# A change to a kernel

A Trainium2 kernel in Tile. Each change is traced through the code before it is run; then its result is given, and at the end why.

## The inputs

From the reference program:

~~~python
D_MODEL = 1024
BATCH = 1
SEQ = 256
DEPTH = 1
N_MEM = 256
SC_WIDTH = D_MODEL
SC_KERNEL = 3
CF_WIDTH = D_MODEL
CF_KERNEL = 31
XA_HEADS = 4
XA_HEAD_DIM = D_MODEL // XA_HEADS
PEER_HEADS = 8
PEER_NKEYS = 128
PEER_TOPK = 16
PEER_QDIM = 256
PEER_HALF = PEER_QDIM // 2
PEER_EXPERTS = PEER_NKEYS * PEER_NKEYS
PEER_CHUNK = 128
IN_COLS = 3 * SC_WIDTH + 2 * CF_WIDTH + 2 * D_MODEL
EPS = 1e-6
N_HEADS_A = 8
N_KV_A = 2
HEAD_DIM_A = 64
WINDOW = 128
BLOCK = 128
N_HEADS_B = 8
QK_NOPE = 64
QK_ROPE = 32
V_DIM_B = 64
Q_LORA = 256
KV_LORA = 128
ROPE_THETA = 10000.0
D_FF = 4 * D_MODEL
WIDTH_A = N_HEADS_A * HEAD_DIM_A
WIDTH_B = N_HEADS_B * V_DIM_B
KV_WIDTH_A = N_KV_A * HEAD_DIM_A
Q_HEAD_B = QK_NOPE + QK_ROPE
KV_HEAD_B = QK_NOPE + V_DIM_B
SPLITS = (D_MODEL, D_MODEL, WIDTH_A, KV_WIDTH_A, KV_WIDTH_A, Q_LORA, KV_LORA, QK_ROPE)
D_IN = int(sum(SPLITS))
SPLIT_IDX = tuple(int(i) for i in np.cumsum(SPLITS)[:-1])
_drawn_inputs = setup_inputs
def setup_inputs(seed=0):
    out = dict(first_inputs(seed))
    for name, value in second_inputs(seed + 1).items():
        if name != "x":
            out[name + "_2"] = value
    return out
def setup_inputs(seed=0):
    import zlib
    import numpy as np
    out = dict(_drawn_inputs(seed))
    spreads = {}
    factors = {'cf_b_pw1': 2.769,
     'cf_ln_g': 2.745,
     'cf_ln_b': 2.704,
     'norm_xa_g': 5.932,
     'norm_mem_g': 4.809,
     'q_a_norm_2': 7.439,
     'kv_a_norm_2': 4.657,
     'post_norm_mix_2': 3.743,
     'pre_norm_mlp_2': 12.825,
     'post_norm_mlp_2': 16.539,
     'sinks_2': 5.993}
    for name, (base, spread) in spreads.items():
        noise = np.random.default_rng([zlib.crc32(name.encode()), seed]).standard_normal(out[name].shape)
        drawn = base * np.exp(spread * noise) if base else spread * noise
        out[name] = __import__('jax').numpy.asarray(drawn.astype(out[name].dtype))
    for name, factor in factors.items():
        out[name] = (out[name] * factor).astype(out[name].dtype)
    return out
~~~

## The kernel

This version passes the check below. Parts that the changes do not touch are left out, as marked.

~~~python
from collections import deque
from contextlib import ExitStack
import numpy as np
import concourse.bass as bass
import concourse.tile as tile
from concourse import mybir
from concourse._compat import with_exitstack
import concourse._compat as _compat
def _quiet(msg, *args, **kwargs):
    kwargs.pop("level", None)
_compat.warn_once_per_call_stack = _quiet
_compat.log.warn_once_per_call_stack = _quiet
# ... lines 13 to 18 left out
OP = mybir.AluOpType
AX = mybir.AxisListType
PSUM = bass.MemoryType.PSUM
D = 1024
S = 256
KT = 8
EPS = 1e-6
# ... lines 26 to 37 left out
CC = {"ident": 0, "sel": 128, "mask": 256, "mdiag": 384, "iota": 640, "freq": 768, "sign": 769}
NCONST = 770
class Op:
    __slots__ = ("eng", "cost", "fn", "deps", "ev", "chain")
    def __init__(self, eng, cost, fn=None, deps=(), ev=None, chain=True):
        if fn is None:
            cost, fn = 0.0, cost
        self.eng, self.cost, self.fn, self.deps, self.ev, self.chain = eng, cost, fn, deps, ev, chain
# ... lines 46 to 50 left out
class Sched:
# ... lines 52 to 54 left out
        self.ev = {}
# ... lines 56 to 61 left out
    def est(self, co):
        op = co.op
        t = co.ready if op.chain else co.last
# ... lines 65 to 73 left out
        for eng, cost, bias in op.eng:
            st = max(t, self.vt[eng])
            if best is None or st + cost + bias < best[0]:
                best = (st + cost + bias, st, eng, cost)
        return best[1:]
    def emit(self, co, st, eng, cost):
# ... lines 80 to 84 left out
        self.vt[eng] = st + cost
        fin = st + cost + self.LAT
        if op.chain:
# ... lines 88 to 94 left out
    def pick(self, horizon):
        best = None
        for co in self.cos:
# ... lines 98 to 100 left out
            st, eng, cost = e
            if st >= horizon and not (eng == "pe" and st <= self.vt["pe"]):
                continue
            key = st + co.prio
            if best is None or key < best[0]:
                best = (key, co, st, eng, cost)
# ... lines 107 to 120 left out
        return max((self.ev[e] for e in evs), default=0.0)
# ... lines 122 to 140 left out
def c_dve(n, ap=0, fast=False):
    return 66 + n / (1.92 if fast else 0.96) + 60 * ap
def c_act(n, ap=0):
    return 93 + n / 1.2 + 93 * ap
# ... lines 145 to 149 left out
def tile_kernel(ctx, tc, A, out, dbg=None):
    nc = tc.nc
    V, ACT, POOL, PE, SP = nc.vector, nc.scalar, nc.gpsimd, nc.tensor, nc.sync
    ENG = {"dve": V, "pool": POOL, "act": ACT}
    sch = Sched()
    cpool = ctx.enter_context(tc.tile_pool(name="const", bufs=1))
# ... lines 156 to 165 left out
        mmlog.append(None)
        return mm.tile([128, 512], F32, tag="mm", name="mmb")
    def msb():
        return ms.tile([128, 512], F32, tag="ms", name="msb")
    def tt(o, a, b, op):
        return lambda e="dve": ENG[e].tensor_tensor(o, a, b, op=op)
    def act(o, a, f, **kw):
        return lambda e="act": ACT.activation(o, a, f, **kw)
    def either(n):
# ... lines 175 to 181 stand in the diff
    def vcol(name, j=0, w=1):
# ... lines 183 to 189 stand in the diff
    def keep_warm(n, deps):
        def f():
            wb = msb()
            for _ in range(n):
                PE.matmul(wb[:, 0:128], onesD, onesD, start=True, stop=True)
        sch.pe(214.0 * n, list(deps), f)
    units = []
    state = {"load": 0, "split": 0, "done": 0, "t": {}}
    def done(i):
# ... lines 199 to 201 left out
    def split_gen(u):
# ... lines 203 to 205 left out
        yield Op("act", c_act(1024), lambda: ACT.activation(h, w, AF.Copy), deps=u["wdep"], ev=("H", u["i"]))
        l = wpool.tile([128, 8, 128], FR, tag="wl", bufs=NL, name="wl")
        u["L"] = l
        yield Op((("pool", 2303.0, u.get("bias", -2000.0)), ("dve", c_dve(1024), 0.0)),
                 lambda e: ENG[e].tensor_tensor(l, w, h.bitcast(F32), op=OP.subtract), ev=("L", u["i"]))
    def split_halves(u):
# ... lines 212 to 215 left out
        for q in range(2):
            r = slice(4 * q, 4 * q + 4)
            yield Op("act", c_act(512), act(h[:, r], w[:, r], AF.Copy), deps=u["wdep"][q:] or u["wdep"], ev=("H", i, q))
        for q in range(2):
            r = slice(4 * q, 4 * q + 4)
            yield Op((("pool", c_pool(512), 0.0), ("dve", c_dve(512), 0.0)),
                     tt(l[:, r], w[:, r], h[:, r].bitcast(F32), OP.subtract), deps=[("H", i, q)], chain=False,
# ... lines 223 to 225 left out
    def ahead(i):
        while state["load"] < len(units) and state["load"] <= i + 3:
# ... lines 228 to 235 left out
            SP.dma_start(w, u["src"])
            st = max(sch.vt["sp"], sch.ev[lev(n - NW)] if n >= NW else 0.0)
            sch.vt["sp"] = st + 1400.0
            sch.ev[("W", n)] = st + 3400.0
# ... lines 240 to 251 left out
    def lin(u, mov, post, deps=(), M=128):
# ... lines 253 to 263 left out
    def blk(u, ks, deps, first, last, low=True, high=True):
        i, p = u["i"], u["p"]
        def f():
            n = 0
            todo = []
            for k in ks:
                xh, xl = u["mov"](k)
                if high:
                    todo += [(u["H"][:, k, :], xh), (u["H"][:, k, :], xl)]
            if low:
                for k in ks:
                    todo.append((u["L"][:, k, :], u["mov"](k)[0]))
            for a, b in todo:
                PE.matmul(p[:, :S], a, b, start=first and n == 0, stop=last and n == len(todo) - 1)
                n += 1
# ... lines 279 to 309 left out
        for k in range(nearly, 8):
            blk(u, [k], [kdeps(k)], False, k == 7)
            blk(v, [k], [kdeps(k)], False, k == 7)
        finish(u)
        finish(v)
    def sumsq_step(tmp_pool, acc, src, k, deps, ev, sq=None):
        if k == 0:
            yield Op("act", c_act(S), act(acc, src, AF.Square), deps=deps, ev=ev)
        else:
# ... lines 319 to 334 stand in the diff
    def hl_gain(H, L, src, g, n, hev, lev, deps=()):
        yield Op("act", c_act(n, 1), act(H, src, AF.Copy, scale=g), deps=deps, ev=hev)
        yield Op("dve", c_dve(n, 1),
# ... lines 338 to 344 stand in the diff
    x = P1.tile([128, 8, S], F32, name="x")
    mem = P1.tile([128, 8, S], F32, tag="m8", name="mem")
    e0 = [epool.tile([128, 8, S], FR, tag=t, name="e0" + t) for t in ("e0a", "e0b")]
    sqT = P1.tile([128, 8, S], F32, tag="gc", name="sqT")
    R0 = T1.tile([128, S], F32, tag="R", bufs=3, name="R0")
    def start():
        u = units[0]
        u["w"] = wpool.tile([128, 8, 128], F32, tag="w", bufs=NW, name="w")
        u["halves"], u["wdep"] = True, [("W", 0, 0), ("W", 0, 1)]
        SP.dma_start(x[:, 0:2], A["xT"][:, 0:2])
        SP.dma_start(u["w"][:, 0:4], u["src"][:, 0:4])
        SP.dma_start(u["w"][:, 4:8], u["src"][:, 4:8])
        for c in range(1, 4):
            SP.dma_start(x[:, 2 * c:2 * c + 2], A["xT"][:, 2 * c:2 * c + 2])
        for c in range(4):
            sch.ev["x", c] = 2900.0 + 750.0 * c + (1500.0 if c else 0.0)
        sch.ev["W", 0, 0], sch.ev["W", 0, 1] = 3650.0, 4400.0
        sch.vt["sp"] = 5200.0
        state["load"] = state["split"] = 1
# ... lines 364 to 369 stand in the diff
        sch.spawn(stat0(), ready=3000.0, prio=60.0)
        sch.spawn(later(), ready=50000.0)
    def later():
        yield Op("act", c_act(128), act(identr, ident, AF.Copy))
        yield Op("dve", c_dve(8), tt(g12, vcol("final_g", 0, 8), vcol("pre_mix", 0, 8), OP.mult))
    def prep0(k):
        g = vcol("norm_mix_g", k)
        yield Op((("act", c_act(S, 1), 0.0), ("dve", c_dve(S, 1, True), 0.0)),
                 lambda e: act(e0[0][:, k], x[:, k], AF.Copy, scale=g)() if e == "act" else
# ... lines 379 to 381 left out
    def pair_sumsq(src, deps):
        acc = sqT[:, 0:2]
        for c in range(4):
            t = sqT[:, 2 * c:2 * c + 2]
            y = src[:, 2 * c:2 * c + 2]
            yield Op((("act", c_act(512), 0.0), ("pool", c_pool(512), 0.0)), lambda e, t=t, y=y:
                     ACT.activation(t, y, AF.Square) if e == "act" else POOL.tensor_tensor(t, y, y, op=OP.mult),
                     deps=deps(c), chain=False)
# ... lines 390 to 394 left out
        yield from rstd(sqT[:, 0], R0, (), "R0")
    memHL = P1.tile([128, 2, 8, S], FR, tag="mHL", name="memHL")
    Rm = T1.tile([128, S], F32, tag="R", bufs=3, name="Rm")
    def stat_mem():
        yield from pair_sumsq(mem, lambda c: ())
        yield from rstd(sqT[:, 0], Rm, (), "Rm")
    def prep_mem(k):
        t = T1.tile([128, S], F32, tag="mt", bufs=2, name="mt")
        yield Op(either(S), tt(t, mem[:, k], Rm, OP.mult), deps=["Rm"])
# ... lines 404 to 410 stand in the diff
        if c < 3:
            return
        t = max(sch.vt["sp"], sch.vt["pe"]) + 3000.0
        sch.spawn(stat_mem(), ready=t, prio=400.0)
        def lane(ks):
            for k in ks:
                yield from prep_mem(k)
        for i in range(2):
            sch.spawn(lane(range(i, 8, 2)), ready=t, prio=400.0)
    def xg(k):
        return e0[0][:, k], e0[1][:, k]
    def mulR(p, R, dst, rdep, ev=None):
        return Op("dve", c_dve(S), tt(dst, p[:, :S], R, OP.mult), deps=[rdep], ev=ev)
    glu = P1.tile([128, 8, 30 + S], F32, name="glu")
    cc = P1.tile([128, 8, S], F32, name="cc")
    POOL.memset(glu[:, :, 0:30], 0.0)
# ... lines 427 to 438 left out
    def plain(p, dst, ev=None):
        return Op("act", c_act(S), act(dst, p[:, :S], AF.Copy), ev=ev)
# ... lines 441 to 446 left out
    def post_g(j):
        def g(p):
# ... lines 449 to 454 left out
            yield Op("act", c_act(S, 1), act(t, src, AF.Sigmoid, bias=vcol("b_pw1", 8 + j)))
# ... lines 456 to 469 left out
    def post_x(j):
        def g(p):
# ... lines 472 to 474 left out
            yield Op("pool", 40.0, lambda: POOL.memset(b[:, 0:2], 0.0))
# ... lines 476 to 491 left out
    def post_gate(key, j):
        def g(p):
            yield Op("act", c_act(S), act(gates[key][:, j], p[:, :S], AF.Sigmoid), ev=(key, j))
# ... lines 495 to 508 left out
    def layer_norm():
        acc = T1.tile([128, S], F32, tag="acc", name="accl")
        M0 = T1.tile([128, S], F32, tag="R", bufs=3, name="M0")
        Rl = T1.tile([128, S], F32, tag="R", bufs=3, name="Rl")
        ln["mu"], ln["R"] = M0, Rl
# ... lines 514 to 517 left out
        def f():
            b[0] = msb()
            PE.matmul(b[0][:, :S], onesD, acc, start=True, stop=True)
        yield Op("pe", 430.0, f)
        yield Op("act", c_act(S), lambda: ACT.activation(M0, b[0][:, :S], AF.Copy, scale=8.0 / 7.0), ev="M0")
        acc2 = T1.tile([128, S], F32, tag="acc", name="acc2")
        t7 = T1.tile([128, S], F32, tag="mt", bufs=2, name="t7")
        for j in range(8):
            t = t7 if j == 7 else T1.tile([128, S], F32, tag="cfa", bufs=3, name="cm")
            yield Op("dve" if j == 7 else either(S), *((c_dve(S),) if j == 7 else ()), tt(t, cc[:, j], M0, OP.subtract),
                     deps=[("cc", j)], chain=False, ev="t7" if j == 7 else None)
# ... lines 529 to 532 left out
        c = [None, None]
        def f1():
            c[0], c[1] = msb(), msb()
            PE.matmul(c[0][:, :S], onesD, t7, start=True, stop=True)
            PE.matmul(c[1][:, :S], onesD, acc2, start=True, stop=True)
        yield Op("pe", 860.0, f1)
        d2 = T1.tile([128, S], F32, tag="cfa", bufs=3, name="d2")
        yield Op("dve", c_dve(S), lambda: V.tensor_tensor(M0, M0, c[0][:, :S], op=OP.add), ev="mu")
        yield Op("act", c_act(S), lambda: ACT.activation(d2, c[0][:, :S], AF.Square), chain=False)
# ... lines 542 to 548 stand in the diff
        yield Op(either(S), lambda e="dve": ENG[e].tensor_tensor(cc[:, j], cc[:, j], ln["R"], op=OP.mult), deps=["Rl"])
        yield Op("act", c_act(S, 2), act(cc[:, j], cc[:, j], AF.Silu, scale=vcol("ln_g", j), bias=vcol("ln_b", j)))
        yield Op("act", c_act(S), act(cfHL[:, 0, j], cc[:, j], AF.Copy))
        yield Op("dve", c_dve(S), tt(cfHL[:, 1, j], cc[:, j], cfHL[:, 0, j].bitcast(F32), OP.subtract), ev=("cf", j))
    kHL = P1.tile([128, 2, 8, S], FR, name="kHL")
    vHL = P1.tile([128, 2, 2, D], FR, name="vHL")
    def mov_mem(k):
        return memHL[:, 0, k], memHL[:, 1, k]
    def post_k(n):
        def g(p):
            yield Op("act", c_act(S), act(kHL[:, 0, n], p[:, :S], AF.Copy))
# ... lines 560 to 562 left out
    def go_v(n):
        b = None
        for q in range(2):
# ... lines 566 to 573 left out
            def f(low):
                for m in range(2):
                    o = b[:, m * S:(m + 1) * S]
                    for k in range(4):
                        lh = memHL[:, 0, 4 * q + k, m * 128:(m + 1) * 128]
                        ll = memHL[:, 1, 4 * q + k, m * 128:(m + 1) * 128]
                        if not low:
                            PE.matmul(o, lh, wh[:, k], start=m == 0 and q == 0 and k == 0, stop=False,
                                      skip_group_check=True)
                            PE.matmul(o, ll, wh[:, k], start=False, stop=False, skip_group_check=True)
                        else:
                            PE.matmul(o, lh, wl[:, k], start=False, stop=q == 1 and k == 3, skip_group_check=True)
# ... lines 586 to 590 left out
    def post_v(n):
        def g(p):
# ... lines 593 to 595 left out
            yield Op("act", c_act(512), act(H, src, AF.Copy))
            yield Op("dve", c_dve(512), tt(L, src, H.bitcast(F32), OP.subtract), ev=("v", n))
        return g
    W = A
# ... lines 600 to 612 left out
    for i, (key, j) in enumerate(order2):
# ... lines 614 to 650 left out
    first = True
    sch.spawn(layer_norm(), prio=0.0)
    start()
    for key, j in order:
# ... lines 655 to 657 left out
        if first:
            go_k(u, lambda k: ("xg", k))
            first = False
        else:
            go(u)
    for i, (key, j) in enumerate(order2):
# ... lines 664 to 705 left out
    R1 = T1.tile([128, S], F32, tag="R", bufs=3, name="R1")
    def post_res(n, xt, H, L, gname, acc, ev, stat_ev, tmp, spill=None):
# ... lines 708 to 724 left out
    if dbg is not None and "x_mix" in dbg:
        sch.need([("s1", 7)])
        SP.dma_start(dbg["x_mix"], x)
# ... lines 728 to 736 left out
    def head_xa(h):
        b = {}
        def scores():
            p = b["s"] = msb()
            for t in range(2):
                n = 0
                for e in (2 * h, 2 * h + 1):
                    for a, c in ((0, 0), (0, 1), (1, 0)):
                        PE.matmul(p[:, t * S:(t + 1) * S], qHL[:, a, e, t * 128:(t + 1) * 128], kHL[:, c, e],
# ... lines 746 to 753 left out
        for t in range(2):
            yield Op("act", c_act(S, 2), lambda t=t: ACT.activation(
                pr[:, t], b["s"][:, t * S:(t + 1) * S], AF.Exp, scale=0.0625, bias=mx[:, 2 + t:3 + t],
                accum_out=mx[:, 4 + t:5 + t]))
        yield Op("dve", 80.0, lambda: V.reciprocal(mx[:, 6:8], mx[:, 4:6]))
# ... lines 759 to 761 left out
        def tr():
            p = b["t"] = msb()
            for m in range(2):
                for t in range(2):
                    PE.transpose(p[:, m * S + t * 128:m * S + (t + 1) * 128], pr[:, t, m * 128:(m + 1) * 128], ident)
        yield Op("pe", 4 * 215.0, tr)
        pT = pTs[:, h % 2]
        yield Op("act", c_act(512), lambda: ACT.activation(pT[:, 0], b["t"].rearrange("p (m t) -> p m t", m=2),
                                                           AF.Copy))
        yield Op("dve", c_dve(512), lambda: V.tensor_tensor(
            pT[:, 1], b["t"].rearrange("p (m t) -> p m t", m=2), pT[:, 0].bitcast(F32), op=OP.subtract))
        def ov():
            p = b["o"] = msb()
            for i in range(2):
                e = 2 * h + i
                n = 0
                for m in range(2):
                    for a, c in ((0, 0), (0, 1), (1, 0)):
                        PE.matmul(p[:, i * S:(i + 1) * S], vHL[:, a, m, e * 128:(e + 1) * 128], pT[:, c, m],
# ... lines 781 to 784 left out
        yield Op("act", c_act(512), lambda: ACT.activation(oA[:, 2 * h:2 * h + 2], src(), AF.Copy))
# ... lines 786 to 799 left out
    acc2 = cpool.tile([128, S], F32, name="accp")
    RpD = cpool.tile([128, 384], F32, name="RpD")
# ... lines 802 to 813 left out
    hT = cpool.tile([128, 2, S], F32, name="hT")
# ... lines 815 to 822 left out
    if dbg is not None and "p1" in dbg:
        SP.dma_start(dbg["p1"], x)
# ... lines 825 to 833 left out
    SP.dma_start(skF, A["subkeys"])
# ... lines 835 to 854 left out
    iota = cst[:, CC["iota"]:CC["iota"] + 128]
    def prep_sk():
        yield Op("act", c_act(256), act(skHL[:, 0], skF, AF.Copy))
# ... lines 858 to 860 left out
    def post_pq(n):
        h, q = divmod(n, 2)
        def g(p):
# ... lines 864 to 866 left out
            def f():
                if q == 0:
                    hb[h] = msb()
                b = hb[h]
                for t_ in range(2):
                    c0 = (t_ * 2 + q) * 128
                    for i, (a, c) in enumerate(((0, 0), (1, 0), (0, 1))):
                        PE.matmul(b[:, c0:c0 + 128], pqF[:, n, a, t_ * 128:(t_ + 1) * 128], skHL[:, c, q],
                                  start=i == 0, stop=i == 2)
            yield Op("pe", c_mm(128, 6), f, deps=["sk"])
            if q == 1:
                yield Op("act", c_act(512), lambda: ACT.activation(
                    scr[:, h * 512:(h + 1) * 512], hb[h], AF.Copy), ev=("sco", h))
        return g
    def top16(val, idx, src, tmp, n, ev=None, deps=()):
        yield Op("dve", c_dve(n), lambda: V.max(val[:, 0:8], src), deps=deps)
        yield Op("dve", c_dve(n), lambda: V.max_index(idx[:, 0:8], val[:, 0:8], src), chain=False)
        yield Op("dve", c_dve(n), lambda: V.match_replace(tmp, val[:, 0:8], src, LOW), chain=False)
        yield Op("dve", c_dve(n), lambda: V.max(val[:, 8:16], tmp))
        yield Op("dve", c_dve(n), lambda: V.max_index(idx[:, 8:16], val[:, 8:16], tmp), ev=ev)
    def topk_head(h):
        for t in range(2):
# ... lines 889 to 892 left out
            yield Op("dve", c_dve(256), lambda c=c, t=t: V.tensor_tensor(
                c.rearrange("p (a b) -> p a b", a=16), TS[:, t, h, 0][:, :, None].to_broadcast([128, 16, 16]),
                TS[:, t, h, 1][:, None, :].to_broadcast([128, 16, 16]), op=OP.add))
            yield from top16(FS[:, t, h], FP[:, t, h], c, cscr[t], 256, ev=("fin", h, t))
    def select(t):
        deps = [("fin", h, t) for h in range(8)]
        fs = FS[:, t]
        g3 = GF[:, t].rearrange("p (h r) -> p h r", h=8)
        yield Op("dve", c_dve(128), lambda: V.tensor_tensor(
            g3, fs, fs[:, :, 0:1].to_broadcast([128, 8, 16]), op=OP.subtract), deps=deps)
# ... lines 903 to 905 left out
        yield Op("dve", 130.0, lambda: V.reciprocal(sm, sm))
        yield Op("dve", c_dve(128), lambda: V.tensor_tensor(
            g3, g3, sm[:, :, None].to_broadcast([128, 8, 16]), op=OP.mult))
# ... lines 909 to 914 left out
        for q, (pos, dst) in enumerate(((AFi, IF), (BFi, JF))):
            for c in range(2):
                eq = EQ[c].rearrange("p (s r) -> p s r", r=16)
                eq4 = EQ[c].rearrange("p (h s r) -> p h s r", h=4, r=16)
                yield Op("dve", c_dve(1024), lambda eq=eq, pos=pos, c=c: V.tensor_tensor(
                    eq, pos[:, t, c * 64:(c + 1) * 64][:, :, None].to_broadcast([128, 64, 16]),
                    iota[:, None, 0:16].to_broadcast([128, 64, 16]), op=OP.is_equal))
                yield Op(either(1024), lambda e, eq4=eq4, c=c, q=q: ENG[e].tensor_tensor(
                    eq4, eq4, TIF[:, t, 4 * c:4 * c + 4, q][:, :, None, :].to_broadcast([128, 4, 16, 16]),
# ... lines 924 to 927 left out
        def f():
            b[0] = msb()
            for i, s in enumerate((IF, JF, GF)):
                PE.transpose(b[0][:, i * 128:(i + 1) * 128], s[:, t], ident)
        yield Op("pe", 3 * 215.0, f)
        cs = slice(t * 128, (t + 1) * 128)
        yield Op("act", c_act(128), lambda: ACT.activation(sel["i"][:, cs], b[0][:, 0:128], AF.Copy))
        yield Op("act", c_act(128), lambda: ACT.activation(sel["j"][:, cs], b[0][:, 128:256], AF.Copy))
        r = EQ[0][:, 0:128]
        yield Op("act", c_act(128), lambda: ACT.activation(sel[0][:, cs], b[0][:, 256:384], AF.Copy, scale=GS))
# ... lines 938 to 953 left out
    for i, key in enumerate(("i", "j", 0, 1)):
        sel[key] = sm_[:, i * S:(i + 1) * S]
    iotax = sm_[:, 5 * S:9 * S].rearrange("p (n t) -> p n t", t=8)
    def prep_iota():
        yield Op("dve", c_dve(1024), lambda: V.tensor_copy(iotax, iota[:, :, None].to_broadcast([128, 128, 8])),
# ... lines 959 to 969 left out
    def gbatch(hh, t0, pool):
# ... lines 971 to 976 left out
        bc = lambda v, n: v[:, None, sl].to_broadcast([128, n, 8])
# ... lines 978 to 985 left out
        def f():
            b[0] = pool()
            for t in range(8):
                for i in range(2):
                    PE.matmul(b[0][:, t * 64:(t + 1) * 64], ohJ[:, :, t], gI[i][:, :, t], start=i == 0, stop=i == 1)
# ... lines 991 to 1004 left out
    for n in range(128):
# ... lines 1006 to 1008 left out
        if n == 64:
            sch.need([("U", 62), ("sel", 0), ("sel", 1)])
            if dbg is not None and "scr" in dbg:
                SP.dma_start(dbg["scr"].rearrange("p a b -> p (a b)"), scr[:, 4608:6656])
# ... lines 1013 to 1018 left out
    if dbg is not None and "U1" in dbg:
        SP.dma_start(dbg["U1"], Ah[1][:, 40:48])
    sch.need([("Z", 0, t0) for t0 in range(0, 256, 8)])
    if dbg is not None and "Z0" in dbg:
        SP.dma_start(dbg["Z0"], Ah[0][:, 40:48])
# ... lines 1024 to 1031 left out
    def z_split(n):
        src = Ah[n // 64][:, n % 64]
        H, L = zs(n)
        deps = [("Z", n // 64, t0) for t0 in range(0, 256, 8)] if n >= 64 else ()
        yield Op("act", c_act(S), act(H, src, AF.Copy), deps=deps)
        yield Op("dve", c_dve(S), tt(L, src, H.bitcast(F32), OP.subtract), ev=("zz", n))
    def distances():
# ... lines 1039 to 1043 left out
        for i, (op, arg) in enumerate(((OP.arith_shift_right, 12), (OP.bitwise_and, 4095))):
# ... lines 1045 to 1056 left out
    def acc_unit(u, n, accs, opH, opL, deps, first, last):
        ahead(u["i"])
        sch.need([("H", u["i"])])
        def f(low):
            def h():
                for d in range(8):
                    o = accs[d // 2][:, (d % 2) * S:(d % 2 + 1) * S]
                    if not low:
                        PE.matmul(o, u["H"][:, d, :], opH, start=first and d % 2 == 0, stop=False,
                                  skip_group_check=True)
                        PE.matmul(o, u["H"][:, d, :], opL, start=False, stop=False, skip_group_check=True)
                    else:
                        PE.matmul(o, u["L"][:, d, :], opH, start=False, stop=last, skip_group_check=True)
            return h
# ... lines 1071 to 1076 left out
    pos_cols = bass.AP(tensor=A["pos"].tensor, offset=A["pos"].offset, ap=[[1, 128], [128, 2]])
    pos_rows = bass.AP(tensor=A["pos"].tensor, offset=A["pos"].offset, ap=[[0, 128], [1, S]])
# ... lines 1079 to 1088 left out
    def angles():
# ... lines 1090 to 1092 left out
        yield Op("dve", c_dve(S, 1), lambda: V.tensor_scalar(
            ang, ang, cst[:, CC["freq"]:CC["freq"] + 1], None, op0=OP.mult))
        for scale in (32768.0, 1.0):
            yield Op("dve", c_dve(S), lambda scale=scale: V.tensor_scalar(
                kk, ang, float(1.0 / (TWO_PI * scale)), None, op0=OP.mult))
            yield Op("dve", c_dve(S), lambda: V.tensor_scalar(kk, kk, MAGIC, None, op0=OP.add))
            yield Op("dve", c_dve(S), lambda: V.tensor_scalar(kk, kk, -MAGIC, None, op0=OP.add))
            for c in parts:
                yield Op("dve", c_dve(S), lambda c=c, scale=scale: V.scalar_tensor_tensor(
                    ang, kk, -c * scale, ang, op0=OP.mult, op1=OP.add))
# ... lines 1103 to 1107 left out
        yield Op("act", c_act(S, 1), act(sinT, ang, AF.Sin, scale=cst[:, CC["sign"]:CC["sign"] + 1]), ev="cos")
# ... lines 1109 to 1113 left out
    def acc_last(us, accs, ops, depsl, bank_done):
# ... lines 1115 to 1117 left out
        for b in range(4):
            def f(b=b):
                for u, (opH, opL) in zip(us, ops):
                    for d in (2 * b, 2 * b + 1):
                        o = accs[b][:, (d % 2) * S:(d % 2 + 1) * S]
                        for w, x in (("H", opH), ("H", opL), ("L", opH)):
                            PE.matmul(o, u[w][:, d, :], x, start=False, stop=u is us[-1] and w == "L",
                                      skip_group_check=True)
# ... lines 1126 to 1133 left out
    for n in range(128 - NLAST):
        if n in (8, 14, 20, 26):
            c = (n - 8) // 6
            SP.dma_start(xr[:, 2 * c:2 * c + 2], xd[:, 2 * c:2 * c + 2])
        if n == 72:
            angS[0] = epool.tile([128, 8, S], F32, tag="e0a", name="angS")
            SP.dma_start(angS[0][:, 0].bitcast(I32), pos_rows)
            SP.dma_start(angS[0][:, 4, 0:2].bitcast(I32), pos_cols)
# ... lines 1142 to 1166 left out
    def x1_squares(i):
        acc = (aS1, aS2)[i]
        for b in range(4):
            t = acc if b == 0 else T3.tile([128, 2, S], F32, tag="sg", bufs=3, name="sg")
            deps = [("x1", 2 * b), ("x1", 2 * b + 1)]
            if i == 0:
                yield Op("act", c_act(512), act(t, x1[:, 2 * b:2 * b + 2], AF.Square), deps=deps, chain=False)
            else:
                for q in range(2):
                    yield Op("act", c_act(S, 1), act(t[:, q], x1[:, 2 * b + q], AF.Square,
                                                     scale=vcol("final_g", 2 * b + q)), deps=deps, chain=False)
            if b:
                yield Op(either(512), tt(acc, acc, t, OP.add), ev=("aS", i, b))
    def x1_stats():
# ... lines 1181 to 1183 left out
        def f():
            b[0], b[1] = vacc[0], vacc[1]
            PE.matmul(b[0][:, :S], onesD, aS1[:, 0], start=True, stop=True)
            PE.matmul(b[1][:, :S], onesD, aS2[:, 0], start=True, stop=True)
        yield Op("pe", 860.0, f)
        yield Op("act", c_act(S), lambda: ACT.activation(RA, b[0][:, :S], AF.Identity, bias=epsc[:, 0:1]))
        yield Op("dve", c_dve(S), lambda: V.scalar_tensor_tensor(
            RR, RA, EPS, b[1][:, :S], op0=OP.mult, op1=OP.add))
        yield Op("act", 310.0, act(RR, RR, AF.Sqrt))
        yield Op("dve", 1670.0, lambda: V.reciprocal(RR, RR), ev="RR")
        yield Op("act", 310.0, act(RA, RA, AF.Sqrt))
        yield Op("dve", 1670.0, lambda: V.reciprocal(RA, RA), ev="RA")
# ... lines 1196 to 1205 left out
    if dbg is not None and "x1" in dbg:
        sch.need([("x1", 7)])
        SP.dma_start(dbg["x1"], x1)
    if dbg is not None and "xn" in dbg:
        sch.need([("xn", 7)])
        SP.dma_start(dbg["xn"], xn)
# ... lines 1212 to 1215 left out
    def setup3():
        yield Op("act", c_act(128), act(selr, cst[:, CC["sel"]:CC["sel"] + 128], AF.Copy))
        yield Op("act", c_act(128), act(mdr, cst[:, CC["mdiag"]:CC["mdiag"] + 128], AF.Copy), ev="mdr")
# ... lines 1219 to 1236 left out
    def clear():
        for t, ev in ((krM, "clr"), (kaM, "cla")):
            yield Op("pool", 1800.0, lambda t=t: POOL.memset(t.bitcast(F32), 0.0), ev=ev)
        for t, ev in zip(knM, ("cln0", "cln1")):
            for h in range(2):
                yield Op("pool", 900.0, lambda t=t, h=h: POOL.memset(t[:, 4 * h:4 * h + 4].bitcast(F32), 0.0),
# ... lines 1243 to 1248 left out
    def post_cq(i):
        def g(p):
# ... lines 1251 to 1254 left out
            if i == 1:
                yield from rstd(accq, Rq, [("sq", 1)], "Rq", scale=float(D // 256), bank=lambda: vacc[0])
# ... lines 1257 to 1259 left out
    def post_ckv(p):
# ... lines 1261 to 1264 left out
        yield from rstd(a, Rk, (), "Rk", scale=float(D // 128), bank=lambda: vacc[1])
        yield Op(either(S), tt(t, t, Rk, OP.mult))
        yield from hl_gain(ckHL[:, 0], ckHL[:, 1], t, vcol("kv_a_g"), S, None, "ckv")
    def post_kr(p):
# ... lines 1269 to 1271 left out
        yield Op(either(S), tt(t, t, csk, OP.mult), deps=["csk"])
        yield from hl(kk[:, 0], kk[:, 1], t, S, None, None)
        b = [None]
        def f():
            b[0] = vacc[2]
            for i in range(2):
                PE.matmul(b[0][:, :S], selr, kk[:, i], start=i == 0, stop=i == 1)
        yield Op("pe", c_mm(S, 2), f, deps=["mdr", ("qa", 0)])
        for q in range(4):
            r = slice(32 * q, 32 * q + 32)
            yield Op("act", c_act(S), lambda r=r, q=q: ACT.activation(krM[r, 0, q], b[0][r, :S], AF.Copy),
# ... lines 1283 to 1291 left out
    def post_ka(p):
        t = tmp3()
        yield mulR(p, RR, t, "RR")
        for q in range(2):
            r = slice(64 * q, 64 * q + 64)
            yield Op("act", c_act(S), lambda r=r, q=q: ACT.activation(kaM[r, 0, q], t[r], AF.Copy),
# ... lines 1298 to 1300 left out
    def post_va(p):
# ... lines 1302 to 1304 left out
        def f():
            b[0] = vacc[3]
            for i in range(2):
                PE.transpose(b[0][:, i * 128:(i + 1) * 128], t[:, i * 128:(i + 1) * 128], ident)
        yield Op("pe", 430.0, f, deps=[("qa", 1)])
        src = lambda: b[0][:, :S].rearrange("p (s c) -> p s c", s=2)
        yield Op("act", c_act(S), lambda: ACT.activation(vaP[:, 0], src(), AF.Copy))
# ... lines 1312 to 1331 left out
    def tail(lane, pev, free, scale):
# ... lines 1333 to 1338 left out
        yield Op("dve", 70.0, lambda: V.tensor_scalar(mx[:, 2:4], mx[:, 0:2], -scale, None, op0=OP.mult))
        for i in range(2):
            last = i == 1
            yield Op("act", c_act(256 - 128 * i, 2), lambda i=i: ACT.activation(
                pr[:, dst[i][0]:dst[i][1]], src[:, sl[i][0]:sl[i][1]], AF.Exp, scale=scale, bias=mx[:, 2 + i:3 + i],
                accum_out=mx[:, 4 + i:5 + i]), ev=("ex",) + pev if last else None)
        yield Op("dve", 80.0, lambda: V.reciprocal(mx[:, 6:8], mx[:, 4:6]))
# ... lines 1346 to 1349 left out
        def tr():
            for i, c in enumerate((257, 1, 129)):
                PE.transpose(b[:, i * 128:(i + 1) * 128], pr[:, c:c + 128], ident)
        yield Op("pe", 3 * 215.0, tr)
        yield Op("act", c_act(384), lambda: ACT.activation(pT[:, 0], b[:, 0:384], AF.Copy), deps=free)
        yield Op("dve", c_dve(384), lambda: V.tensor_tensor(
            pT[:, 1], b[:, 0:384], pT[:, 0].bitcast(F32), op=OP.subtract), ev=("pt",) + pev)
    def head_a(h, lane, pev, free):
        i, kv = h % 4, h // 4
        pr, b = prT[:, lane], LB[lane]
        yield Op("dve", c_dve(384), lambda: V.scalar_tensor_tensor(
            pr[:, 1:385], dist, -(2.0 ** -(h + 1)), cst[:, CC["mask"]:CC["mask"] + 384], op0=OP.mult, op1=OP.add))
        yield Op("dve", 70.0, lambda: V.tensor_copy(pr[:, 0:386:385], vcol("sinks", h).to_broadcast([128, 2])))
        def f():
            for t, o, w in ((1, 0, 256), (0, 256, 128)):
                for n, (a, c) in enumerate(((0, 0), (0, 1), (1, 0))):
                    PE.matmul(b[:, o:o + w], qaHL[:, a, i, t * 128:(t + 1) * 128], kaM[:, c, kv, 0:w],
                              start=n == 0, stop=n == 2)
        yield Op("pe", c_mm(S, 3) + c_mm(S, 3), f, deps=[("qa", i), "ka"] + (free if lane % 2 == 0 or pev[1] < 2 else []),
                 chain=False)
# ... lines 1370 to 1372 left out
    def head_b(h, lane, pev, free):
        b = LB[lane]
        def f():
            for t, o, w in ((1, 0, 256), (0, 256, 128)):
                tsl = slice(t * 128, (t + 1) * 128)
                for n, (a, c) in enumerate(((0, 0), (0, 1), (1, 0))):
                    PE.matmul(b[:, o:o + w], qnHL[:, a, h // 2, tsl], knM[c][:, h, 0:w], start=n == 0, stop=False,
                              skip_group_check=True)
                    PE.matmul(b[:, o:o + w], qrHL[:, a, h // 4, tsl], krM[:, c, h % 4, 0:w], start=False, stop=False,
                              skip_group_check=True)
                PE.matmul(b[:, o + w - 128:o + w], identr, mdr, start=False, stop=True, skip_group_check=True)
# ... lines 1384 to 1386 left out
    def attn(pairs, group, q):
        free = first_free[2 * group + q]
        for kind, i in pairs:
            h = (i, 4 + i)[q] if kind == "a" else 2 * i + q
            yield from (head_a if kind == "a" else head_b)(h, 2 * group + q, (kind, i, q), free)
            free = [("o" + kind, i)]
    first_free = (["Rq", ("qa", 0)], ["Rk", ("qa", 1)], ["kr"], ["va"])
    def outs(pairs, group):
        b = LB[2 * group]
        for kind, i in pairs:
            def f():
                for q in range(2):
                    pT = pTs[:, 2 * group + q]
                    n = 0
                    for s, (c0, c1), o0 in ((0, (0, 256), 0), (1, (256, 384), 128)):
                        for a, c in ((0, 0), (0, 1), (1, 0)):
                            v = vaP[:, a, s] if kind == "a" else vbP[:, a, s, i * 128:(i + 1) * 128]
                            PE.matmul(b[:, q * S + o0:(q + 1) * S], v, pT[:, c, c0:c1], start=n == 0, stop=n == 5,
                                      skip_group_check=True)
                            n += 1
            vd = ["va"] if kind == "a" else [("vb", 0), ("vb", 1), "kvb"]
            yield Op("pe", c_mm(S, 12), f, deps=[("pt", kind, i, 0), ("pt", kind, i, 1)] + vd)
            oHL = oaHL if kind == "a" else obHL[0]
            for q in range(2):
                r = slice(64 * q, 64 * q + 64)
                yield Op("act", c_act(S), lambda r=r, q=q: ACT.activation(
                    oHL[r, 0, i], b[r, q * S:(q + 1) * S], AF.Copy))
                yield Op("dve", c_dve(S), lambda r=r, q=q: V.tensor_tensor(
                    oHL[r, 1, i], b[r, q * S:(q + 1) * S], oHL[r, 0, i].bitcast(F32), op=OP.subtract),
                    ev=("o" + kind, i) if q == 1 else None)
# ... lines 1417 to 1422 left out
    def qb_tile(u, m, n):
        p = mmb()
        qbp[n] = p
        def f():
            i = 0
            for k in range(2):
                for w, c in (("H", 0), ("H", 1), ("L", 0)):
                    PE.matmul(p[:, :S], u[w][:, m * 2 + k, :], cqHL[:, c, k], start=i == 0, stop=i == 5)
                    i += 1
# ... lines 1432 to 1471 left out
    def post_kn(n, p):
        for q in range(2):
            r = slice(64 * q, 64 * q + 64)
            yield Op("act", c_act(S), lambda r=r, q=q: ACT.activation(knM[0][r, 2 * n + q], p[r, :S], AF.Copy),
# ... lines 1476 to 1479 left out
    def post_vb(s, p):
        yield Op("act", c_act(512), lambda: ACT.activation(vbP[:, 0, s], p, AF.Copy))
# ... lines 1482 to 1487 left out
    for n in range(4):
        p = mmb()
        def f(n=n, p=p):
            for i, (w, c) in enumerate((("H", 0), ("H", 1), ("L", 0))):
                PE.matmul(p[:, :S], u[w][:, n, :], ckHL[:, c], start=i == 0, stop=i == 2)
        sch.pe(c_mm(S, 3), [("H", u["i"]), ("L", u["i"]), "ckv"], f)
        mmlog[-1] = sch.spawn(post_kn(n, p), prio=-100.0, ready=sch.vt["pe"] + 150)
    for s in range(2):
        p = mmb()
        def f(s=s, p=p):
            for i, (w, c) in enumerate((("H", 0), ("H", 1), ("L", 0))):
                PE.matmul(p, ckHL[:, c, s * 128:(s + 1) * 128], u[w][:, 4:8, :], start=i == 0, stop=i == 2)
        sch.pe(c_mm(512, 3), [("H", u["i"]), ("L", u["i"]), "ckv"], f)
        mmlog[-1] = sch.spawn(post_vb(s, p), prio=-100.0, ready=sch.vt["pe"] + 150)
    done(u["i"])
# ... lines 1503 to 1509 stand in the diff
                yield Op("act", c_act(512), act(d, d, AF.Sigmoid), deps=[(key, "raw", j), (key, "raw", j + 1)],
                         chain=False, ev=(key, j // 2))
        yield from warm()
    sch.spawn(gate_sigmoid(), prio=0.0)
    go_gates(16 - len(gdone))
    sga, sgb = sg["ga"], sg["gb"]
    mgF = [epool.tile([128, 8, S], FR, tag=t, name="m" + t) for t in ("e0a", "e0b")]
    def go_o(u, n):
        begin(u)
        p = u["p"]
        for half, src, key in ((0, oaHL, "oa"), (1, obHL[0], "ob")):
            for k in range(4):
                def f(half=half, src=src, k=k):
                    o = p[:, half * S:(half + 1) * S]
                    PE.matmul(o, u["H"][:, half * 4 + k, :], src[:, 0, k], start=k == 0, stop=False)
                    PE.matmul(o, u["H"][:, half * 4 + k, :], src[:, 1, k], start=False, stop=False)
                    PE.matmul(o, u["L"][:, half * 4 + k, :], src[:, 0, k], start=False, stop=k == 3)
# ... lines 1527 to 1545 left out
    def post_out(n):
        def g(p):
            dst = accy[:, 0] if n == 0 else accy[:, 1] if n == 7 else T3.tile([128, S], F32, tag="sq", bufs=2, name="sq")
            yield Op("act", c_act(S), act(dst, p[:, :S], AF.Square), ev=("q3", n))
            yield Op("act", c_act(S, 1), act(yg[:, n], p[:, :S], AF.Copy, scale=vcol("post_mix", n)), ev=("yg", n))
# ... lines 1551 to 1563 left out
        yield Op(either(S), tt(y, y, R3, OP.mult), deps=["R3", ("yg", n)])
        yield Op(either(S), tt(xn[:, n], xn[:, n], y, OP.add), deps=[("xn", n)], ev=("x2", n))
        yield from hl_gain(eu[0][:, n], eu[1][:, n], xn[:, n], vcol("pre_mlp", n), S, None, ("x2g", n))
    def x2_squares():
        for c in range(4):
            t = acc4 if c == 0 else T3.tile([128, 2, S], F32, tag="sg", bufs=3, name="sg")
            yield Op("act", c_act(512), act(t, xn[:, 2 * c:2 * c + 2], AF.Square),
                     deps=[("x2", 2 * c), ("x2", 2 * c + 1)], chain=False)
# ... lines 1572 to 1599 left out
    def fin_bank(b):
# ... lines 1601 to 1604 left out
        for i, n in enumerate(ns):
            yield Op("act", c_act(S), act(dst[i], src[i], AF.Square), chain=False, ev=("q5", n))
        for i, n in enumerate(ns):
            if 0 < n < 7:
                yield Op((("dve", c_dve(S), 0.0), ("pool", c_pool(S), 300.0 if n > 4 else 0.0)),
                         tt(acc5[:, 0], acc5[:, 0], dst[i], OP.add), deps=[("q5", n), ("q5", 0)],
                         chain=False, ev=("s5", n))
        for i, n in enumerate(ns):
            yield Op((("act", c_act(S, 1), 0.0), ("dve", c_dve(S, 1), 0.0)), lambda e, i=i, n=n:
                     ACT.activation(yg[:, n], src[i], AF.Copy, scale=vcol("post_mlp", n)) if e == "act" else
                     V.tensor_scalar(yg[:, n], src[i], vcol("post_mlp", n), None, op0=OP.mult),
                     deps=[("q5", ns[1])], chain=False, ev=("yd", n))
    def fin():
        yield from rstd([acc5[:, 0], acc5[:, 1]], R5, [("s5", n) for n in range(1, 7)] + [("q5", 7)], "R5", bank=mmb)
        for n in range(0, 8, 2):
            r = R5[:, None, :].to_broadcast([128, 2, S])
            y, xx = yg[:, n:n + 2], xn[:, n:n + 2]
            eng = [("dve", c_dve(512), 0.0)] if n < 6 else [("pool", c_pool(512), 0.0)]
            yield Op(eng, tt(y, y, r, OP.mult), deps=["R5", ("yd", n), ("yd", n + 1)], chain=False)
            yield Op(eng, tt(y, y, xx, OP.add))
            yield Op("sp", 100.0, lambda n=n: SP.dma_start(out[:, n:n + 2], yg[:, n:n + 2]))
# ... lines 1626 to 1640 left out
def _layout(i):
# ... lines 1642 to 1668 left out
    a["cst"] = c
    a["w_in"] = _units(g["w_in"][0])
    kv = g["w_kv"][0]
    a["w_k"] = _units(kv[:, :D])
    a["w_v"] = np.ascontiguousarray(
        kv[:, D:].reshape(2, 4, 128, 4, 256).transpose(3, 0, 2, 1, 4).reshape(8, 128, 8, 128))
# ... lines 1675 to 1700 left out
def kernel(**inputs):
# ... lines 1702 to 1705 left out
    for name, a in _layout(inputs).items():
        arrays[f"in_{name}_dram"] = a
        aps[name] = nc.dram_tensor(f"in_{name}_dram", a.shape, mybir.dt.from_np(a.dtype), kind="ExternalInput").ap()
    o = nc.dram_tensor("out_0_dram", (128, 8, S), F32, kind="ExternalOutput").ap()
# ... lines 1710 to 1713 left out
    return np.ascontiguousarray(y.transpose(2, 1, 0).reshape(1, S, D))
~~~

## The check

Each version is built for the chip and then run in the instruction-level simulator with its race detector on. The run must end, and the outputs must be finite and agree with the reference within bounds. A version can fail by a data race, a semaphore race, a deadlock, NaN or inf, wrong values, a read of memory that it has not written, or a refusal by the build. The simulator fills memory that was never written with NaN and refuses most reads of bytes that still belong to an earlier tile. Tile gives a tile its slot at its first write; tiles of one tag take their slots in the order in which the code first writes them, while other ready work may be reordered; a deadlock over slots is found when the kernel is built.

## Change 1, to the kernel above

~~~diff
--- before.py
+++ after.py
@@ -175,7 +175,7 @@
         return (("dve", c_dve(n), 0.0), ("pool", c_pool(n), 0.0))
     vec = cpool.tile([128, NV], F32, name="vec")
     cst = cpool.tile([128, NCONST], F32, name="cst")
-    epsc = cpool.tile([128, 1], F32, name="epsc")
+    epsc = cpool.tile([128, 2], F32, name="epsc")
     onesD = cpool.tile([128, 128], F32, name="onesD")
     identr = cpool.tile([128, 128], FR, name="identr")
     g12 = cpool.tile([128, 8], F32, name="g12")
@@ -183,7 +183,8 @@
         return vec[:, VC[name] + j:VC[name] + j + w]
     ident = cst[:, 0:128]
     ACT.dma_start(vec[:, 0:24], A["vec"][:, 0:24])
-    POOL.memset(epsc, EPS)
+    POOL.memset(epsc[:, 0:1], EPS)
+    POOL.memset(epsc[:, 1:2], EPS / D ** 2)
     POOL.memset(onesD, 1.0 / D)
     NW, NH, NL = 3, 3, 3
     NWARM, NKEEP = 10, 0
@@ -319,16 +320,32 @@
             t = tmp_pool.tile([128, S], F32, tag="sq", bufs=2, name="sq")
             yield Op("act", c_act(S), act(t, src, AF.Square), deps=deps)
             yield Op(either(S), tt(acc, acc, t, OP.add), ev=ev)
+    def tokens(o, accs, first=True):
+        for t in range(2):
+            for i, a in enumerate(accs):
+                PE.matmul(o[:, t:t + 1], a[:, t * 128:(t + 1) * 128], onesD[:, 0:1],
+                          start=first and t == 0 and i == 0, stop=i == len(accs) - 1, skip_group_check=True)
+    def spread(R, st, bank, ev, n=2):
+        dg = cpool.tile([128, n, 128], F32, tag="dg", name="dg")
+        def f():
+            b = bank()
+            for i in range(n):
+                PE.matmul(b[:, i * 128:(i + 1) * 128], onesD, dg[:, i], start=i == 0, stop=True, skip_group_check=True)
+        yield Op("dve", 80.0, lambda: V.reciprocal(st, st))
+        yield Op("dve", c_dve(n * 128), lambda: V.tensor_tensor(
+            dg, ident[:, None, :].to_broadcast([128, n, 128]), st[:, :, None].to_broadcast([128, n, 128]), op=OP.mult))
+        yield Op("pe", 215.0 * n, f)
+        yield Op("act", c_act(n * 128), lambda: ACT.activation(R, bank()[:, :n * 128], AF.Copy), ev=ev)
     def rstd(acc, R, deps, ev, scale=1.0, bank=None):
         b = [None]
         accs = acc if isinstance(acc, (list, tuple)) else [acc]
+        st = cpool.tile([128, 2], F32, tag="st", bufs=4, name="st")
         def f():
             b[0] = (bank or msb)()
-            for i, a in enumerate(accs):
-                PE.matmul(b[0][:, :S], onesD, a, start=i == 0, stop=i == len(accs) - 1)
+            tokens(b[0][:, 256:258], accs)
         yield Op("pe", 430.0 * len(accs), f, deps=deps)
-        yield Op("act", 1700.0, lambda: ACT.activation(R, b[0][:, :S], AF.Sqrt, bias=epsc[:, 0:1], scale=scale))
-        yield Op("dve", 1670.0, lambda: V.reciprocal(R, R), ev=ev)
+        yield Op("act", 190.0, lambda: ACT.activation(st, b[0][:, 256:258], AF.Sqrt, bias=epsc[:, 1:2], scale=scale / D ** 2))
+        yield from spread(R, st, lambda: b[0], ev)
     def hl(H, L, src, n, hev, lev, src_psum=False):
         yield Op("act", c_act(n), act(H, src, AF.Copy), ev=hev)
         yield Op("dve", c_dve(n), lambda: V.tensor_tensor(L, src, H.bitcast(F32), op=OP.subtract), ev=lev)
@@ -338,7 +355,7 @@
                  lambda: V.scalar_tensor_tensor(L, src, g, H.bitcast(F32), op0=OP.mult, op1=OP.subtract), ev=lev)
     junk = cpool.tile([128, 1], F32, name="junk")
     def warm():
-        yield Op("act", 1380.0, lambda: ACT.activation(junk, epsc, AF.Sqrt))
+        yield Op("act", 1380.0, lambda: ACT.activation(junk, epsc[:, 0:1], AF.Sqrt))
     p1 = ExitStack()
     P1 = p1.enter_context(tc.tile_pool(name="p1", bufs=1))
     T1 = p1.enter_context(tc.tile_pool(name="t1", bufs=2))
@@ -364,6 +381,7 @@
         sch.spawn(split_halves(u), prio=-200.0, ready=0.0)
         keep_warm(NWARM, ())
         ACT.dma_start(vec[:, 24:], A["vec"][:, 24:])
+        ACT.dma_start(ident, A["cst"][:, 0:128])
         sch.spawn(warm(), ready=0.0)
         for k in range(8):
             sch.spawn(prep0(k), ready=3000.0, prio=10.0 * k)
@@ -404,7 +422,7 @@
         yield from hl_gain(memHL[:, 0, k], memHL[:, 1, k], t, vcol("norm_mem_g", k), S, None, ("mem", k))
     def mem_part(c):
         if c == 4:
-            SP.dma_start(cst, A["cst"])
+            SP.dma_start(cst[:, 128:], A["cst"][:, 128:])
             return
         SP.dma_start(mem[:, 2 * c:2 * c + 2], A["memT"][:, 2 * c:2 * c + 2])
         sch.vt["sp"] += 750.0
@@ -542,7 +560,7 @@
         yield Op("dve", c_dve(S), lambda: V.tensor_tensor(d2, c[1][:, :S], d2, op=OP.subtract))
         yield Op("act", 310.0, lambda: ACT.activation(Rl, d2, AF.Sqrt, bias=epsc[:, 0:1]))
         yield Op("dve", 1670.0, lambda: V.reciprocal(Rl, Rl), ev="Rl")
-        yield Op("act", 1400.0, lambda: ACT.activation(junk, epsc, AF.Silu), chain=False)
+        yield Op("act", 1400.0, lambda: ACT.activation(junk, epsc[:, 0:1], AF.Silu), chain=False)
     def ln_tile(j):
         yield Op(either(S), lambda e="dve": ENG[e].tensor_tensor(cc[:, j], cc[:, j], ln["mu"], op=OP.subtract),
                  deps=["mu", "gates"])
@@ -1503,7 +1521,7 @@
     obHL[0] = P3a.tile([128, 2, 4, S], FR, tag="ob", name="obHL")
     sch.ev["kvb"] = sch.vt["pe"]
     def gate_sigmoid():
-        yield Op("act", 1400.0, lambda: ACT.activation(junk, epsc, AF.Sigmoid), deps=[("ex", kind, i, q) for kind in "ab" for i in range(4) for q in range(2)])
+        yield Op("act", 1400.0, lambda: ACT.activation(junk, epsc[:, 0:1], AF.Sigmoid), deps=[("ex", kind, i, q) for kind in "ab" for i in range(4) for q in range(2)])
         for j in range(0, 8, 2):
             for key in ("ga", "gb"):
                 d = sg[key][:, j:j + 2]
~~~

### Trace

1. The hunks in order:
 - `epsc` grows to [128, 2] in `cpool`. Column 0 holds EPS, column 1 holds EPS / D ** 2, by two POOL memsets.
 - New `tokens` writes columns of a PSUM bank. New `spread` adds tag "dg" ([128, 2, 128] F32, pool default of one buffer). `rstd` adds tag "st" ([128, 2], bufs=4), writes bank columns 256:258, then 0:256.
 - `warm` reads `epsc[:, 0:1]`.
 - `start` adds an ACT-queue DMA of `ident`, which is cst columns 0:128.
 - `mem_part(4)` loads cst columns 128: only.
 - The Silu and Sigmoid table warmers read `epsc[:, 0:1]`.

2. `epsc`. Does any printed reader still take the wrong width? `ACT.activation(junk, epsc[:, 0:1], ...)` appears three times with `junk` [128, 1]. `layer_norm` uses `bias=epsc[:, 0:1]`, and so does `x1_stats`. The only reader of column 1 is the new Sqrt. Both columns have a memset before any generator is spawned, so no bias is unwritten or changed in meaning.

3. Shape and operand roles of `tokens`. `PE.matmul(o[:, t:t + 1], a[:, t * 128:(t + 1) * 128], onesD[:, 0:1], ...)` computes lhsT.T @ rhs. The stationary operand is [128 features, 128 tokens] and the moving one is [128, 1], so the output is [128 tokens, 1]. For t=0 it covers tokens 0..127, for t=1 tokens 128..255. With `o = b[0][:, 256:258]` the bytes are 1024..1031 of a 2048-byte bank, inside one bank. The value is sum / 1024, the same mean that the old broadcast product gave. Both operands are F32 in SBUF and the output is fp32 in PSUM.

4. Written bits in `tokens`. With one accumulator: t=0, i=0 has start true; t=1, i=0 has start false. Does t=1 add to stale data? The Trainium skill's PSUM page says that first_mm clears the bits over the whole 2 KiB bank on the quadrants written, and that a later matmul overwrites where the bit is clear. M=128 covers all four quadrants, so column 257 has a clear bit and is overwritten. With two accumulators, as in `fin` with `[acc5[:, 0], acc5[:, 1]]`, the order is (t0,i0 start), (t0,i1 adds), (t1,i0 overwrites), (t1,i1 adds). Correct. `skip_group_check=True` is passed, so the group that is stopped at t=0 and continued without a start at t=1 does not meet the group check.

5. Written bits in `spread`. i=0 writes columns 0:128 with start, clearing the bank. i=1 writes 128:256 with start false onto clear bits and overwrites. The statistics in 256:258 lose only their bits. They were already read by the Sqrt, because `dg` depends on `st`, which depends on that activation. No old value in vacc columns 0:256 is added in.

6. The arithmetic. Sqrt gives sqrt(mean * scale / D² + EPS / D²) = sqrt(scale * mean + EPS) / D. The reciprocal is D * rstd per token. `dg` is ident times st: dg[p, i, c] = delta(p, c) * st[p, i]. The product with `onesD` gives for every partition sum_p (1/D) * delta(p, c) * D * rstd = rstd of token 128 i + c. Columns i*128+c match the token order of R. For `scale=float(D // 256)` = 4.0 the mean over 256 features is restored as before. Magnitudes: the smallest argument is about 9.5e-13 and its root about 9.8e-7, a normal fp32 number with reciprocal near 1e6. Multiplication by 1/1024 is a power of two, and the other terms of the sum are exact zeros. Rounding stays at the earlier level, so the later top-16 selection gets no coarser input.

7. Views. `ident[:, None, :].to_broadcast([128, n, 128])` and `st[:, :, None].to_broadcast([128, n, 128])` both become [128, 2, 128], the shape of `dg`. All start at partition 0 in SBUF, so the two-input quadrant hazard of VectorE does not arise. `bank()[:, :256]` to R is [128, 256], as before. Is any accumulator other than 2-D, so that `a[:, t * 128:...]` would slice a wrong axis? Printed callers pass `sqT[:, 0]` and `acc5[:, 0]`, 2-D slices of 256 columns; `accq` and `a` are declared on omitted lines, and were moving operands for a 256-column output.

8. Who writes `ident` before its first read? The first `rstd` is for R0 in `stat0`, in the first phase, well before `mem_part(4)`. The old full load would have come too late in program order. The new `ACT.dma_start(ident, A["cst"][:, 0:128])` stands in `start()` before `sch.spawn(stat0(), ...)`, so the write precedes the read in program order and Tile adds the wait. The DRAM source has 770 columns; 0:128 and 128:770 cover it exactly. The destinations are disjoint, so the two DMAs need no order. `later` reads `ident` after this too. The other cst fields (sel, mask, mdiag, iota, freq, sign) start at 128 or above and are still loaded.

9. Slot "dg", one buffer. Can two `spread` calls overlap? Say A's multiply is traced, then B's, then A's PE read. B's first write waits for A's release, which needs A's two matmuls. Those need `dg` A (written) and A's bank (already held by its tokens). They do not need anything of B, and they run on PE, not on VectorE, where B's write is blocked. "dg" therefore likely closes for A, then B.

10. Can "dg" and the PSUM tag "ms" form a cycle? The bank is now held from the token matmul through the final Copy, longer than before. One such cycle would be B holding the only bank while A, earlier in "dg" order, waits for one. `layer_norm` draws `c[0], c[1] = msb(), msb()` together, so "ms" likely has at least two buffers in a passing kernel. R0 and Rm both use `sqT`, and Rq and Rk use vacc[0] and vacc[1], drawing no new tile. Three unfinished rstd chains on "ms" are not seen. A blocked msb user elsewhere likely waits on a chain that can proceed. "st" has four buffers and at most two are seen live.

11. The vacc banks. Could another user write vacc[0] between tokens and the Copy? `x1_stats` uses vacc[0] and vacc[1] with its results in RA and RR. The printed consumers scale by R after "RR", and RA's bank read is emitted before RR in the same chain. Attention lane 0 starts on `["Rq", ("qa", 0)]` and lane 1 on `["Rk", ("qa", 1)]`, and "Rq" and "Rk" are now emitted by the final Copy, so the longer use is covered. `post_kr` uses vacc[2] and `post_va` vacc[3]. For `fin`, `b[0]` is fetched once by `mmb` and `bank=lambda: b[0]` hands back the same tile; `spread` does not draw a second one.

12. Space: dg adds 1024 bytes per partition, and st and epsc far less. The total cannot be formed from the printed lines. This is small growth.

13. Weighing. The riskiest new access is the read of `ident` by the first `spread`; it is closed by the DMA added in `start()`. The next is the unstarted write of the second column, closed by the bank-wide clear. No fault was found. What remains is the unseen space total and unseen `rstd` callers. The forecast is that the version passes.

Verdict before the run: it passes the check (chance of passing: 82 in 100).

### Result

The version passed the check.

## Why change 1 passed

A near version read memory that it had not written, or went out of bounds:

~~~text
RuntimeError: Attempt to read data for sbuf tensor cst_75 (id: 7) accessed memory that's uninitialized
~~~

From that version to this one:

~~~diff
--- before.py
+++ after.py
@@ -382,4 +382,5 @@
         keep_warm(NWARM, ())
         ACT.dma_start(vec[:, 24:], A["vec"][:, 24:])
+        ACT.dma_start(ident, A["cst"][:, 0:128])
         sch.spawn(warm(), ready=0.0)
         for k in range(8):
@@ -422,5 +423,5 @@
     def mem_part(c):
         if c == 4:
-            SP.dma_start(cst, A["cst"])
+            SP.dma_start(cst[:, 128:], A["cst"][:, 128:])
             return
         SP.dma_start(mem[:, 2 * c:2 * c + 2], A["memT"][:, 2 * c:2 * c + 2])
~~~

The place most likely to break was the first read of `ident`. `ident = cst[:, 0:128]` is only a view. In the kernel before the change, `cst` was filled by `SP.dma_start(cst, A["cst"])` in `mem_part(4)`, and `rstd` did not read it. The new `spread` multiplies `ident[:, None, :]` by the reciprocals, and `rstd` now ends in `spread`. The first caller is the R0 statistics, spawned by `start()`.

`ACT.dma_start(ident, A["cst"][:, 0:128])` in `start()` stands before `sch.spawn(stat0(), ...)`, so the write precedes the read in program order and Tile derives the wait. The later load shrinks to `cst[:, 128:]`; together the two DMAs cover each of the 770 columns once.

The near version lacks exactly this early load and keeps the whole load in `mem_part(4)`. Its run stopped with a read of `cst_75` that "accessed memory that's uninitialized"; the reader is likely the `dg` multiply for R0. The deciding rule comes from the message: bytes must be written before they are read. Tile, for its part, orders a read only after writes already traced.

The second output column is safe as well. By the Trainium skill's page "PSUM — Partial Sum Buffer", the first matmul's start clears the bits of the whole bank in the quadrants written, so column 257 is overwritten, not added to.

On a chip. No chip run of this version is shown, and a pass in the simulator leaves that open.

The trace in hindsight. The forecast was right. Step 8 decided it: it asked who writes `ident` before the first `rstd` and named the DMA in `start()`. Steps 4 and 5 closed the start flags. Step 10 did not close its question: its lower bound of two buffers for "ms" is only likely, the actual count is on left-out lines, and "Three unfinished rstd chains on "ms" are not seen" is an absence, not a proof. Step 7 left the shapes of `accq` and `a` open, and steps 12 and 13 left space and unseen `rstd` callers open. The pass settles these for the build and the simulator.

To carry over. When a shared helper starts to read a constant that its old form did not need, find the helper's earliest caller and check that the DMA filling those bytes is issued before it in program order, not merely somewhere in the kernel.
